# A change to a kernel

A Trainium2 kernel in raw Bass. Each change is traced through the code before it is run; then its result is given, and at the end why.

## The inputs

From the reference program:

~~~python
D_MODEL = 1024
BATCH = 1
SEQ = 256
DEPTH = 2
ATTN_HEAD_DIM = 64
ATTN_HEADS = D_MODEL // (2 * ATTN_HEAD_DIM)
ATTN_WIDTH = ATTN_HEADS * 2 * ATTN_HEAD_DIM
Q_BLOCK = 128
NUM_BUCKETS = 32
MAX_EXACT = NUM_BUCKETS // 2
MAX_DISTANCE = 128
SSD_D_INNER = 2 * D_MODEL
SSD_HEAD_DIM = 64
SSD_HEADS = SSD_D_INNER // SSD_HEAD_DIM
SSD_GROUPS = 4
SSD_D_STATE = 128
SSD_CONV = 4
SSD_CHUNK = 128
SSD_CONV_DIM = SSD_D_INNER + 2 * SSD_GROUPS * SSD_D_STATE
SSD_IN_DIM = 2 * SSD_D_INNER + 2 * SSD_GROUPS * SSD_D_STATE + SSD_HEADS
FFN_DIM = D_MODEL * 7 // 2
N_EXPERTS = 8
TOP_K = 2
NORM_EPS = 1e-6
kernel_name = "hybrid_diffattn_ssd_moe"
_drawn_inputs = setup_inputs
def setup_inputs(seed: int = 0) -> dict:
    key = jax.random.key(seed)
    ks = iter(jax.random.split(key, 40))
    n_even = (DEPTH + 1) // 2
    n_odd = DEPTH // 2
    def nrm(shape, scale):
        return jax.random.normal(next(ks), shape, jnp.float32) * scale
    def gain(shape):
        return 1.0 + nrm(shape, 0.02)
    dt0 = jnp.exp(jax.random.uniform(next(ks), (n_odd, SSD_HEADS), jnp.float32)
                  * (math.log(0.1) - math.log(0.001)) + math.log(0.001))
    dt_bias = dt0 + jnp.log(-jnp.expm1(-dt0))
    a_log = jnp.log(jax.random.uniform(next(ks), (n_odd, SSD_HEADS), jnp.float32, minval=1.0, maxval=16.0))
    return {
        "x": nrm((BATCH, SEQ, D_MODEL), 1.0),
        "rel_bias": nrm((NUM_BUCKETS, ATTN_HEADS), 0.5),
        "norm_mix": gain((DEPTH, D_MODEL)),
        "norm_ffn": gain((DEPTH, D_MODEL)),
        "attn_w_in": nrm((n_even, D_MODEL, 3 * ATTN_WIDTH), D_MODEL ** -0.5),
        "attn_q_gain": gain((n_even, ATTN_HEAD_DIM)),
        "attn_k_gain": gain((n_even, ATTN_HEAD_DIM)),
        "attn_lambda": nrm((n_even, 4, ATTN_HEAD_DIM), 0.1),
        "attn_subln": gain((n_even, 2 * ATTN_HEAD_DIM)),
        "attn_w_out": nrm((n_even, ATTN_WIDTH, D_MODEL), ATTN_WIDTH ** -0.5),
        "ffn_w_gate": nrm((n_even, D_MODEL, FFN_DIM), D_MODEL ** -0.5),
        "ffn_w_up": nrm((n_even, D_MODEL, FFN_DIM), D_MODEL ** -0.5),
        "ffn_w_down": nrm((n_even, FFN_DIM, D_MODEL), FFN_DIM ** -0.5),
        "ssd_w_in": nrm((n_odd, D_MODEL, SSD_IN_DIM), D_MODEL ** -0.5),
        "ssd_conv_w": nrm((n_odd, SSD_CONV, SSD_CONV_DIM), SSD_CONV ** -0.5),
        "ssd_conv_b": nrm((n_odd, SSD_CONV_DIM), 0.02),
        "ssd_dt_bias": dt_bias,
        "ssd_a_log": a_log,
        "ssd_d": gain((n_odd, SSD_HEADS)),
        "ssd_norm": gain((n_odd, SSD_D_INNER)),
        "ssd_w_out": nrm((n_odd, SSD_D_INNER, D_MODEL), SSD_D_INNER ** -0.5),
        "moe_router": nrm((n_odd, D_MODEL, N_EXPERTS), D_MODEL ** -0.5),
        "moe_w_gate": nrm((n_odd, N_EXPERTS, D_MODEL, FFN_DIM), D_MODEL ** -0.5),
        "moe_w_up": nrm((n_odd, N_EXPERTS, D_MODEL, FFN_DIM), D_MODEL ** -0.5),
        "moe_w_down": nrm((n_odd, N_EXPERTS, FFN_DIM, D_MODEL), FFN_DIM ** -0.5),
    }
def setup_inputs(seed=0):
    import zlib
    import numpy as np
    out = dict(_drawn_inputs(seed))
    spreads = {}
    factors = {}
    for name, (base, spread) in spreads.items():
        noise = np.random.default_rng([zlib.crc32(name.encode()), seed]).standard_normal(out[name].shape)
        drawn = base * np.exp(spread * noise) if base else spread * noise
        out[name] = __import__('jax').numpy.asarray(drawn.astype(out[name].dtype))
    for name, factor in factors.items():
        out[name] = (out[name] * factor).astype(out[name].dtype)
    return out
~~~

## The kernel

This version passes the check below. Parts that the changes do not touch are left out, as marked.

~~~python
import math
from contextlib import ExitStack
import numpy as np
import concourse.bass as bass
from concourse import mybir
F32 = mybir.dt.float32
F32R = mybir.dt.float32r
I32 = mybir.dt.int32
ALU = mybir.AluOpType
ACT = mybir.ActivationFunctionType
AX_X = mybir.AxisListType.X
P = 128
D = 1024
KD = D // P
T = 256
TT = T // P
# ... lines 17 to 25 left out
E = 8
SLOTS = 96
PASSES = 3
JOBS = E * PASSES
# ... lines 30 to 34 left out
RING = 7
# ... lines 36 to 38 left out
SLOT = 4096
# ... lines 40 to 47 left out
NORM_MIX, NORM_FFN, CONV_B, SSD_NORM, SUBLN, Q_GAIN, K_GAIN = 0, 16, 32, 56, 72, 73, 74
# ... lines 49 to 85 left out
class Chain:
    def __init__(self, eng, sem):
        self.eng, self.sem, self.n = eng, sem, 0
    def link(self, ins):
        self.n += 1
        ins.then_inc(self.sem, 1)
        self.eng.wait_ge(self.sem, self.n)
class Banks:
    def __init__(self, full, free, tile_end):
        self.full, self.free, self.tile_end = full, free, tile_end
        self.count, self.fulls = [0] * 8, [0] * 8
        self.at = {}
    def plan(self, name, bank, tile=None):
        self.at[name] = (bank, self.count[bank], self.fulls[bank], tile)
        self.count[bank] += 1
        self.fulls[bank] += tile is None
    def claim(self, pe, name):
        b, k = self.at[name][:2]
        if k:
            pe.wait_ge(self.free[b], k)
    def finish(self, ins, name):
        assert self.at[name][3] is None
        ins.then_inc(self.full[self.at[name][0]], 1)
    def ready(self, eng, name):
        b, _, k, tile = self.at[name]
        if tile:
            self.tile_end(eng, tile)
        else:
            eng.wait_ge(self.full[b], k + 1)
    def release(self, ins, name):
        ins.then_inc(self.free[self.at[name][0]], 1)
    def released(self, eng, name):
        b, k = self.at[name][:2]
        eng.wait_ge(self.free[b], k + 1)
# ... lines 120 to 154 left out
def hybrid_trunk(nc, x, rel_bias, norm_mix, norm_ffn, attn_w_in, attn_q_gain, attn_k_gain, attn_lambda,
# ... lines 156 to 161 left out
    ET = expert_tiles()
# ... lines 163 to 165 left out
    with ExitStack() as ctx:
        def sb(name, shape, dt=F32):
            return ctx.enter_context(nc.sbuf_tensor(name, shape, dt))
        def sem(name):
            return ctx.enter_context(nc.semaphore(name))
        cst = sb("cst", [P, NCONST])
        colA = sb("colA", [P, 96])
        colB = sb("colB", [P, 80])
        rows = sb("rows", [P, 2, P])
        dcol = sb("dcol", [P, 16])
        small = sb("small", [P, 64])
        rstd = sb("rstd", [P, T + TT])
        relb = sb("relb", [BUCKETS + 1, HEADS])
        flag = sb("flag", [P, 4], I32)
        tables = sb("tables", [P, 768])
# ... lines 181 to 191 left out
        HEAD = KD * T
        SLOT_AT = 4 * HEAD
        mem = sb("mem", [P, SLOT_AT + RING * SLOT])
        xT = mem[:, 0:HEAD].rearrange("p (k t) -> p k t", k=KD)
        hT = mem[:, HEAD:2 * HEAD].rearrange("p (k t) -> p k t", k=KD)
# ... lines 197 to 200 left out
        def carve(spec, region, at, end):
            got = []
            for shape in spec:
                n = int(np.prod(shape))
                v = region[:, at:at + n]
                if len(shape) > 1:
                    names = " ".join("abc"[:len(shape)])
                    v = v.rearrange(f"p ({names}) -> p {names}", **{"abc"[i]: s for i, s in enumerate(shape)})
                got.append(v)
                at += n
            assert at <= end, (at, end)
            return got
        LAYER = (mem, 2 * HEAD, SLOT_AT + 3 * SLOT)
        qT, kT, V, oT, bias, A, L, lam_in, st, sqb, rq = carve(
# ... lines 215 to 224 left out
        hankel = slot_mem(3)[:, TT * D:SLOT].rearrange("p (h t) -> p h t", h=HEADS)
        AT = slot_mem(3)[:, 0:HEADS * 384].rearrange("p (h n) -> p h n", h=HEADS)
        onehot, ubias = tables[0:BUCKETS + 1, 0:NDIST], tables[0:HEADS, 384:384 + NDIST]
# ... lines 228 to 239 stand in the diff
            if n == 0:
                eng.wait_ge(in_first[q], 16)
# ... lines 242 to 251 left out
        def C(name, n=P):
            a, b = CONSTS[name]
            return cst[0:n, a:b]
        bank = [ctx.enter_context(nc.psum_tensor(f"bank{b}", [P, 512], F32)) for b in range(8)]
        full = [sem(f"full{b}") for b in range(8)]
        free = [sem(f"free{b}") for b in range(8)]
# ... lines 258 to 261 left out
        B = Banks(full, free, dense_tile_end)
# ... lines 263 to 269 left out
        for at in range(28):
# ... lines 271 to 303 left out
        for g in range(GROUPS):
# ... lines 305 to 310 left out
            for half in range(2):
                B.plan(("y", g, half), 1 + half)
        for g in range(GROUPS):
# ... lines 314 to 325 stand in the diff
            J.plan(("g", c), c % 2), J.plan(("hidT", c), 6)
        J.plan(("gather", 0), 1), J.plan(("gather", 1), 3)
# ... lines 328 to 342 left out
        def job_claim(eng, name, job):
            b, k = J.at[name][:2]
            eng.wait_ge(free[b], job * USES[b] + (BASE[b] + k))
        def job_released(eng, name, job):
            b, k = J.at[name][:2]
            eng.wait_ge(free[b], job * USES[b] + (BASE[b] + k + 1))
# ... lines 349 to 352 left out
        def job_gathered(eng, job):
            for b in (1, 3):
                eng.wait_ge(free[b], job * USES[b] + BASE[b])
# ... lines 356 to 359 left out
        in_hankel, in_scratch, in_dt, in_router = sem("in_hankel"), sem("in_scratch"), sem("in_dt"), sem("in_router")
        dve_step, act_step = sem("dve_step"), sem("act_step")
        relb_set = sem("relb_set")
        sq_ready = sem("sq_ready")
        sum_ready = sem("sum_ready")
        in_ident, in_mix = sem("in_ident"), sem("in_mix")
        in_first = [sem(f"in_first{q}") for q in range(4)]
        qk_done = sem("qk_done")
# ... lines 368 to 373 stand in the diff
        qk_sq, qk_rstd = sem("qk_sq"), sem("qk_rstd")
        lam_dot, lam_exp, lam_ready = sem("lam_dot"), sem("lam_exp"), sem("lam_ready")
# ... lines 376 to 384 left out
        top_diff, top_exp, sel_ready, flag_ready = (sem(n) for n in ("top_diff", "top_exp", "sel_ready", "flag_ready"))
        place_ready = sem("place_ready")
        list_ready, this_ready = sem("list_ready"), sem("this_ready")
        in_h_rows, in_hrow = sem("in_h_rows"), sem("in_hrow")
        summed = sem("summed")
# ... lines 390 to 393 left out
        table_ready = sem("table_ready")
# ... lines 395 to 424 left out
        def _(sp):
# ... lines 426 to 442 left out
            sp.dma_start(lam_in, attn_lambda.rearrange("o a d -> o (a d)").broadcast_to([P, 4 * HD])).then_inc(in_lam, 16)
# ... lines 444 to 465 left out
            sp.wait_ge(flag_ready, 1)
# ... lines 467 to 472 left out
        def _(pool):
# ... lines 474 to 476 left out
            pool.dma_start(hankel[:, :, :],
                           bass.AP(scratch.tensor, 0, [[1, P], [512, HEADS], [1, T]])).then_inc(in_hankel, 16)
# ... lines 479 to 481 left out
            pool.dma_start(alog[:, 0, :], ssd_a_log[0:1, :].broadcast_to([P, SH])).then_inc(in_dt, 16)
            pool.dma_start(alog[:, 1, :], ssd_dt_bias[0:1, :].broadcast_to([P, SH])).then_inc(in_dt, 16)
            pool.dma_start(router[:, :, :], moe_router[0].rearrange("(k p) n -> p k n", p=P)).then_inc(in_router, 16)
            pool.wait_ge(in_dt, 48)
# ... lines 486 to 491 stand in the diff
                    s_ = sg[:, 2 * (c % 2) + hf, :].rearrange("p (a t) -> p a t", a=2)
                    nc.gpsimd.tensor_tensor(s_, s_, rstd[:, 0:T].unsqueeze(1).broadcast_to([P, 2, T]),
                                            ALU.mult).then_inc(gate_scaled, 1)
            def scale_z(g):
                for hf in range(2):
                    B.released(pool, ("z", g, hf))
# ... lines 498 to 503 stand in the diff
                if g >= 2:
                    B.ready(pool, ("state", g - 2))
# ... lines 506 to 511 left out
                for half in range(2):
                    B.released(pool, ("ab", g, half, 1))
                    nc.gpsimd.tensor_tensor(eC[:, half, :].rearrange("p (h l) -> p h l", l=P),
                                            eC[:, half, :].rearrange("p (h l) -> p h l", l=P),
# ... lines 516 to 527 stand in the diff
                pool.wait_ge(y_ready_e, 2 * (job + 2))
                if job:
                    pool.wait_ge(summed, 16 * (job + 1))
                pool.indirect_dma_start(out[0], bass.IndirectOffsetOnAxis(this_token, 0), ynat[0:SLOTS, :], None,
                                        compute_op=ALU.add).then_inc(summed, 16)
            def fetch_rows(job):
                pool.wait_ge(list_ready, job + 1)
# ... lines 535 to 544 left out
            pool.wait_ge(flag_ready, 1)
            more = pool.value_load(flag[0:1, 0:1], min_val=0, max_val=1)
            with pool.If(more > 0):
                jobs(E, JOBS)
                add_rows(JOBS - 1)
                pool.wait_ge(summed, 16 * (JOBS + 1))
                pool.wait_ge(in_hrow, 16 * JOBS)
            with pool.Else():
                add_rows(E - 1)
                pool.wait_ge(summed, 16 * (E + 1))
                pool.wait_ge(in_hrow, 16 * E)
        @block.tensor
        def _(pe):
            def mm(o, lhsT, rhs, start, stop, shared=False):
                return nc.tensor.matmul(o, lhsT, rhs, start=start, stop=stop, skip_group_check=shared)
# ... lines 560 to 580 left out
            def mean_of_sum(n):
# ... lines 582 to 585 left out
                mm(bank[b][:, 0:T], C("mean_d"), hT[:, 0, :], True, True)
# ... lines 587 to 599 stand in the diff
                    pe.wait_ge(h_lo, 4 * fresh + q + 1)
# ... lines 601 to 752 left out
                        B.finish(nc.tensor.transpose(bank[0][:, T:T + P], BT[:, g, 0:P], C("ident")), ("cb", g))
# ... lines 754 to 801 left out
            for g in range(GROUPS):
                B.claim(pe, ("y_ms", g))
                pe.wait_ge(y_sq, g + 1)
                for b in range(4):
                    last = mm(bank[4 + g][:, 0:T], C("mean_g"), zr[:, 4 * g + b, :], b == 0, b == 3)
# ... lines 807 to 863 stand in the diff
                    b = 1 + 2 * half
                    for q in range(4):
                        d = 4 * half + q
# ... lines 867 to 873 stand in the diff
                        if between:
# ... lines 875 to 896 left out
                def turn_hidden(c):
                    job_claim(pe, ("hidT", c), job)
                    pe.wait_ge(hid_ready, job * NC_F + (c + 1))
                    for j in range(4):
                        last = nc.tensor.transpose(bank[6][:, j * SLOTS:(j + 1) * SLOTS], ehid[0:SLOTS, j * P:(j + 1) * P],
                                                   cst[0:SLOTS, 0:SLOTS])
                    last.then_inc(full[6], 1)
# ... lines 904 to 909 stand in the diff
                    if c == 2:
                        job_claim(pe, "list", job)
                        pe.wait_ge(place_ready, job + 2)
                        slot_list().then_inc(full[7], 1)
                    if 0 < c < NC_F - 1:
                        down_chunk(c - 1)
                def finish_hidden(q):
                    if q == 2:
                        turn_hidden(NC_F - 1)
                    if q == 3:
                        job_claim(pe, ("gather", 0), job)
                        job_claim(pe, ("gather", 1), job)
# ... lines 922 to 928 stand in the diff
            with pe.If(more > 0):
                with pe.Fori(E, JOBS) as job:
                    job_body(job)
        @block.scalar
        def _(act):
            chain = Chain(act, act_step)
            fn = nc.scalar.activation
# ... lines 936 to 948 left out
            def squares(n):
                for b in range(4):
                    B.released(act, (SUMMED[n], b))
                    fn(hT[:, 2 * b:2 * b + 2, :], xT[:, 2 * b:2 * b + 2, :], ACT.Square).then_inc(sq_ready, 1)
            def token_rms(n, width):
                b = B.at["ms", n][0]
                B.ready(act, ("ms", n))
                act.wait_ge(in_const, 16)
                B.release(fn(rstd[:, 0:width], bank[b][:, 0:width], ACT.Ln, bias=C("eps")), ("ms", n))
                B.released(act, ("ms", n))
                fn(rstd[:, 0:width], rstd[:, 0:width], ACT.Exp, scale=-0.5).then_inc(rstd_ready, 1)
# ... lines 960 to 974 left out
            def copy_v(t):
                for tt in range(TT):
                    B.ready(act, ("v", 2 * t + tt))
                    act.wait_ge(rstd_ready, 1)
                    B.release(fn(V[:, tt, t * 512:(t + 1) * 512], bank[2 * t + tt][:, :], ACT.Identity,
                                 scale=rstd[:, T + tt:T + tt + 1]), ("v", 2 * t + tt))
            def attention(at):
# ... lines 982 to 1007 left out
                if at in SCORES_AT:
                    h = SCORES_AT[at]
                    act.wait_ge(logit_ready, h + 1)
                    for m in range(2):
                        for qb in range(2):
                            a, n = m * 384 + qb * P, P + qb * P
                            j = 2 * m + qb
                            last = fn(L[:, h % 2, a:a + n], L[:, h % 2, a:a + n], ACT.Exp,
                                      bias=st[:, h % 2, 4 + j:5 + j], accum_out=st[:, h % 2, 8 + j:9 + j])
# ... lines 1017 to 1042 left out
            def conv_first_tap(t, halves):
                for i in halves:
# ... lines 1045 to 1047 left out
                    for j in range(2):
                        blk = conv_block(i) + j
                        last = fn(cvb[:, i % 2, j * T:(j + 1) * T], xr[:, i % 2, j * T:(j + 1) * T], ACT.Identity,
                                  bias=colB[:, CONV_B + blk:CONV_B + blk + 1], scale=colA[:, 72 + blk:73 + blk])
# ... lines 1052 to 1117 left out
            for n, (kind, t) in enumerate(DT):
# ... lines 1119 to 1185 left out
                if n == 0:
                    act.wait_ge(lam_dot, 2)
                    fn(small[:, 22:24], small[:, 20:22], ACT.Exp).then_inc(lam_exp, 1)
# ... lines 1189 to 1196 left out
                if kind == "ssd_z":
                    core(t)
# ... lines 1199 to 1215 stand in the diff
                    nc.scalar.copy(hTg[:, 0, 4 * half:4 * half + 4, :], bank[1 + 2 * half][:, 0:4 * SLOTS])\
                        .then_inc(hg_hi, 1)
            def copy_result(job):
                act.wait_ge(w_used, job * 4 * NE + WQ)
                act.wait_ge(this_ready, job + 1)
# ... lines 1221 to 1232 stand in the diff
                        act.wait_ge(w_used, job * 4 * NE + (WQ + n - EXPERT_SPLITS + 1))
                        nc.scalar.copy(wsplit[:, EXPERT_BUFFER[n % EXPERT_SPLITS], 0, :].rearrange("p (k n) -> p k n", n=w.shape[2]),
                                       quarter(w, q)).then_inc(w_hi, 1)
                def hidden_hi(c):
                    job_ready(act, ("hidT", c), job)
                    nc.scalar.copy(ehidT[:, c % 2, 0, :, :], bank[6][:, 0:4 * SLOTS]).then_inc(hid_hi, 1)
                for tile in ET:
                    kind, c = tile
                    split(tile)
                    if kind == "up":
# ... lines 1243 to 1252 stand in the diff
            with act.If(more > 0):
                with act.Fori(E, JOBS) as job:
# ... lines 1255 to 1257 left out
        def _(dve):
            chain = Chain(dve, dve_step)
            link = chain.link
            V_ = nc.vector
            tt_, ts_, stt = V_.tensor_tensor, V_.tensor_scalar, V_.scalar_tensor_tensor
# ... lines 1263 to 1265 left out
            def bias_and_skip_tables():
                dve.wait_ge(in_const, 16)
                dve.wait_ge(in_misc, 16 * N_MISC)
                V_.memset(relb[BUCKETS:BUCKETS + 1, :], MASKED).then_inc(relb_set, 1)
                ts_(small[0:SH, 0:16], C("pair_of", SH), small[0:SH, 16:17], None, ALU.mult).then_inc(relb_set, 1)
            def lam_products():
                dve.wait_ge(in_lam, 16)
                for j in range(2):
                    V_.tensor_tensor_reduce(lam_in[:, 2 * j * HD:(2 * j + 1) * HD], lam_in[:, 2 * j * HD:(2 * j + 1) * HD],
                                            lam_in[:, (2 * j + 1) * HD:(2 * j + 2) * HD], 1.0, 0.0, ALU.mult, ALU.add,
                                            small[:, 20 + j:21 + j]).then_inc(lam_dot, 1)
                B.released(dve, "rowsB")
                link(ts_(small[:, 25:26], colB[:, Q_GAIN:Q_GAIN + 1], HD ** -0.5, None, ALU.mult))
                link(ts_(small[:, 26:27], colB[:, SUBLN:SUBLN + 1], 1.0 - LAMBDA_INIT, None, ALU.mult))
            def per_token(out, src):
# ... lines 1281 to 1292 stand in the diff
                              bank[b][:, :].rearrange("p (a t) -> p a t", a=2), ALU.add), (acc, b))
            GAIN_AT = (NORM_MIX, NORM_FFN, NORM_MIX + KD)
# ... lines 1295 to 1303 left out
            def sum_squares(n):
                dve.wait_ge(sq_ready, 4 * n + 4)
# ... lines 1306 to 1310 left out
            def split(n, q):
# ... lines 1312 to 1320 left out
                tt_(lo, quarter(w, q), hi.bitcast(F32), ALU.subtract).then_inc(w_lo, 1)
            def input_lo(tile, src):
                place, i = row_input(tile)
                dve.wait_ge(in_hi, i + 1)
                tt_(place[:, 1], src, place[:, 0].bitcast(F32), ALU.subtract).then_inc(in_lo, 1)
            def lam():
                dve.wait_ge(lam_exp, 1)
                link(tt_(small[:, 24:25], small[:, 23:24], small[:, 22:23], ALU.subtract))
                ts_(small[:, 24:25], small[:, 24:25], -LAMBDA_INIT, None, ALU.add).then_inc(lam_ready, 1)
            def attention(at):
                if at in RAW_SCALE_AT:
                    t = RAW_SCALE_AT[at]
                    dve.wait_ge(rstd_ready, 1)
# ... lines 1334 to 1527 left out
            for n, (kind, t) in enumerate(DT):
# ... lines 1529 to 1602 left out
                if kind == "ssd_z":
                    core(t)
                    if t == GROUPS - 1:
# ... lines 1606 to 1617 stand in the diff
            def best(v, oh_k, m_k, s_k):
                link(V_.tensor_reduce(m_k, v, AX_X, ALU.max))
# ... lines 1620 to 1623 left out
            oh1, oh2, sel, comb = (per_expert(oh[:, j, :]) for j in range(4))
            m1, m2, s1, s2 = (tw[:, 3 + j, 0:TT] for j in range(4))
            best(lg_, oh1, m1, s1)
# ... lines 1627 to 1634 stand in the diff
            token = C("token").unsqueeze(2).broadcast_to([P, TT, E])
            behind = per_expert(tw[:, 11, :])
            link(tt_(behind, bank[1][:, 2 * E:3 * E].unsqueeze(1).broadcast_to([P, TT, E]), token, ALU.add))
            stt(out=tmp, in0=ahead, scalar=2.0, in1=behind, op0=ALU.mult, op1=ALU.subtract)
            link(stt(out=behind, in0=ahead, scalar=-1.0, in1=behind, op0=ALU.mult, op1=ALU.add))
# ... lines 1640 to 1683 stand in the diff
                    dve.wait_ge(hg_hi, job * 2 + (half + 1))
                    b = 1 + 2 * half
                    o = hTg[:, :, 4 * half:4 * half + 4, :]
                    tt_(o[:, 1], bank[b][:, 0:4 * SLOTS].rearrange("p (k n) -> p k n", k=4), o[:, 0].bitcast(F32),
                        ALU.subtract).then_inc(free[b], 1)
            def take_list(job):
                dve.wait_ge(summed, job * 16 + 16)
                dve.wait_ge(list_ready, job + 1)
                V_.tensor_copy(this_token, next_token)
                V_.tensor_copy(this_weight, next_weight).then_inc(this_ready, 1)
# ... lines 1694 to 1709 stand in the diff
                        dve.wait_ge(w_hi, job * 4 * NE + (WQ + n + 1))
                        hi, lo = (wsplit[:, EXPERT_BUFFER[n % EXPERT_SPLITS], part, :].rearrange("p (k n) -> p k n", n=w.shape[2])
                                  for part in range(2))
                        tt_(lo, quarter(w, q), hi.bitcast(F32), ALU.subtract).then_inc(w_lo, 1)
                def hidden(c):
                    job_released(dve, ("g", c), job)
                    tile_finished(dve, ("up", c), job)
                    if c:
                        job_ready(dve, ("hidT", c - 1), job)
                    tt_(ehid[0:SLOTS, :], esg[0:SLOTS, c % 2, :], bank[2 + c % 2][0:SLOTS, :], ALU.mult)\
                        .then_inc(hid_ready, 1)
                def hidden_lo(c):
                    dve.wait_ge(hid_hi, job * NC_F + (c + 1))
                    tt_(ehidT[:, c % 2, 1, :, :], bank[6][:, 0:4 * SLOTS].rearrange("p (k n) -> p k n", k=4),
                        ehidT[:, c % 2, 0, :, :].bitcast(F32), ALU.subtract).then_inc(free[6], 1)
# ... lines 1725 to 1730 stand in the diff
                        take_list(job)
                        places(job + 1)
                    if tile == ("up", 3):
                        next_list(job)
                    if tile == ("gate", 1):
# ... lines 1736 to 1742 stand in the diff
                with dve.Fori(E, JOBS) as job:
                    job_body(job)
# ... lines 1745 to 1761 left out
~~~

## The check

Each version is built for the chip and then run in the instruction-level simulator with its race detector on. The run must end, and the outputs must be finite and agree with the reference within bounds. A version can fail by a data race, a semaphore race, a deadlock, NaN or inf, wrong values, a read of memory that it has not written, or a refusal by the build. The simulator fills memory that was never written with NaN and refuses most reads of bytes that still belong to an earlier tile.

## Change 1, to the kernel above

~~~diff
--- before.py
+++ after.py
@@ -228,12 +228,14 @@
         scratch = nc.dram_tensor("bias_by_distance", (HEADS, 512), F32).ap()
         h_rows = nc.dram_tensor("h_rows", (T, D), F32).ap()
         xnat, hnat = carve([(TT, D), (TT, D)], mem, 2 * HEAD, SLOT_AT)
-        ehid, esg, Pm, ynat = carve([(512,), (2, 512), (TT, SLOTS), (D,)], mem, 0, 2 * HEAD)
+        ehid, esg, Pm, ynat, gain_row = carve([(512,), (2, 512), (TT, SLOTS), (D,), (D,)], mem, 0, 2 * HEAD)
         hrow = hnat[:, 0, :]
         lg, oh, tw, rj, cj, router = carve(
-            [(TT, E), (4, TT * E), (12, TT * E), (TT, JOBS + 1), (TT, JOBS + 1), (KD, E)], tables, 0, 768)
+            [(TT, E), (4, TT * E), (12, TT * E), (TT, JOBS + 1), (TT, JOBS + 2), (KD, E)], tables, 0, 768)
         next_token, this_token = flag[0:SLOTS, 2:3], flag[0:SLOTS, 3:4]
         next_weight, this_weight = small[0:SLOTS, 41:42], small[0:SLOTS, 42:43]
+        next_rate, this_rate = small[0:SLOTS, 43:44], small[0:SLOTS, 44:45]
+        squared = small[:, 46:48]
         dense_in_slot = [sum(1 for n in range(1, ND) if DENSE_SLOT[n % DENSE_RING] == s) for s in range(RING)]
         def weights_landed(eng, n, q):
             slot = DENSE_SLOT[n % DENSE_RING]
@@ -314,12 +316,11 @@
             B.plan(("y_ms", g), 4 + g)
         for b in range(4):
             B.plan(("ssd_acc", b), b, ("ssd_out", 3) if b == 3 else None)
-        B.plan(("ms", 3), 4)
-        for i in range(4):
-            B.plan(("xnat", i), i)
-        for i in range(4):
-            B.plan(("hnat", i), 4 + i)
-        B.plan("logits", 0), B.plan("rank", 1), B.plan("list0", 7)
+        XNAT_BANK = {0: 5, 2: 6, 1: 7, 3: 0}
+        B.plan("logits", 4)
+        for i, b in XNAT_BANK.items():
+            B.plan(("xnat", i), b)
+        B.plan("rank", 1), B.plan("list0", 7)
         dense_uses = list(B.count)
         J = Banks(full, free, None)
         for c in range(NC_F):
@@ -368,6 +369,8 @@
         gate_silu_done, gate_scaled = sem("gate_silu_done"), sem("gate_scaled")
         wdt_ready = sem("wdt_ready")
         taps_done = sem("taps_done")
+        router_ready, in_gain_row, rows_ready = sem("router_ready"), sem("in_gain_row"), sem("rows_ready")
+        token_rate, rate_ready = sem("token_rate"), sem("rate_ready")
         z_scaled = sem("z_scaled")
         rstd_ready = sem("rstd_ready")
         h_ready = sem("h_ready")
@@ -486,6 +489,10 @@
             nc.gpsimd.tensor_tensor(wdt[:, :, :], wdt[:, :, :],
                                     colB[:, NORM_MIX + KD:NORM_MIX + 2 * KD].unsqueeze(2).broadcast_to([P, KD, SH]),
                                     ALU.mult).then_inc(wdt_ready, 1)
+            pool.wait_ge(in_router, 16)
+            nc.gpsimd.tensor_tensor(router[:, :, :], router[:, :, :],
+                                    colB[:, NORM_FFN + KD:NORM_FFN + 2 * KD].unsqueeze(2).broadcast_to([P, KD, E]),
+                                    ALU.mult).then_inc(router_ready, 1)
             for c in range(NC_F):
                 for hf in range(2):
                     pool.wait_ge(gate_silu_done, 2 * c + hf + 1)
@@ -498,6 +505,8 @@
                     z_ = zr[:, 4 * g + 2 * hf:4 * g + 2 * hf + 2, :]
                     nc.gpsimd.tensor_tensor(z_, z_, rstd[:, 0:T].unsqueeze(1).broadcast_to([P, 2, T]),
                                             ALU.mult).then_inc(z_scaled, 1)
+            pool.wait_ge(rstd_ready, 3)
+            pool.dma_start(gain_row[:, :], norm_ffn[1:2, :].broadcast_to([P, D])).then_inc(in_gain_row, 16)
             pool.wait_ge(w0_ready, 1)
             for g in range(GROUPS):
                 B.released(pool, ("xn", g, 0))
@@ -516,12 +525,15 @@
                                             CT[:, g, P:T].unsqueeze(1).broadcast_to([P, 4, P]),
                                             ALU.mult).then_inc(ce_ready, 1)
             scale_z(GROUPS - 1)
-            for i in range(4):
-                B.released(pool, ("hnat", i))
+            pool.wait_ge(in_gain_row, 16)
+            for i in XNAT_BANK:
+                B.released(pool, ("xnat", i))
+                at = (slice(None), i // 2, slice((i % 2) * 512, (i % 2 + 1) * 512))
+                nc.gpsimd.tensor_tensor(hnat[at], xnat[at], gain_row[:, (i % 2) * 512:(i % 2 + 1) * 512],
+                                        ALU.mult).then_inc(rows_ready, 1)
+            pool.dma_start(out[0].rearrange("(a p) n -> p a n", p=P), xnat[:, :, :]).then_inc(summed, 16)
+            pool.wait_ge(rows_ready, 4)
             pool.dma_start(h_rows.rearrange("(a p) n -> p a n", p=P), hnat[:, :, :]).then_inc(in_h_rows, 16)
-            for i in range(4):
-                B.released(pool, ("xnat", i))
-            pool.dma_start(out[0].rearrange("(a p) n -> p a n", p=P), xnat[:, :, :]).then_inc(summed, 16)
             pool.wait_ge(in_h_rows, 16)
             pool.wait_ge(summed, 16)
             def add_rows(job):
@@ -587,13 +599,6 @@
                 for tt in range(TT):
                     last = mm(bank[b][:, T + tt:T + tt + 1], hT[:, 0, tt * P:(tt + 1) * P], C("mean_d")[:, 0:1],
                               True, True)
-                B.finish(last, ("ms", n))
-            def mean_square(n):
-                B.claim(pe, ("ms", n))
-                for k in range(KD):
-                    if k % 2 == 0:
-                        pe.wait_ge(sq_ready, 4 * n + k // 2 + 1)
-                    last = mm(bank[4][:, 0:T], C("mean_d"), hT[:, k, :], k == 0, k == KD - 1)
                 B.finish(last, ("ms", n))
             def project(tile, banks, q, fresh=None):
                 if fresh is not None:
@@ -807,57 +812,53 @@
                 B.finish(last, ("y_ms", g))
             for g in range(GROUPS):
                 down("ssd_acc", ("ssd_out", g), g == 0, g == 3)
-            mean_square(3)
-            for i in range(4):
-                tt, half = i // 2, i % 2
-                B.claim(pe, ("xnat", i))
-                for b in range(4):
-                    last = nc.tensor.transpose(bank[i][:, b * P:(b + 1) * P], xT[:, 4 * half + b, tt * P:(tt + 1) * P],
-                                               C("ident"))
-                B.finish(last, ("xnat", i))
-            pe.wait_ge(in_router, 16)
-            B.claim(pe, "logits")
-            for k in range(KD):
-                pe.wait_ge(h_ready, k + 1)
+            for b in range(4):
+                B.released(pe, ("ssd_acc", b))
+                if b == 0:
+                    pe.wait_ge(router_ready, 1)
+                    B.claim(pe, "logits")
+                for k in (2 * b, 2 * b + 1):
+                    for tt in range(TT):
+                        last = mm(bank[4][:, tt * E:(tt + 1) * E], xT[:, k, tt * P:(tt + 1) * P], router[:, k, :],
+                                  k == 0 and tt == 0, k == KD - 1 and tt == TT - 1, True)
+                if b == 3:
+                    B.finish(last, "logits")
                 for tt in range(TT):
-                    last = mm(bank[0][:, tt * E:(tt + 1) * E], hT[:, k, tt * P:(tt + 1) * P], router[:, k, :],
-                              k == 0 and tt == 0, k == KD - 1 and tt == TT - 1, True)
-            B.finish(last, "logits")
-            for i in range(4):
-                tt, half = i // 2, i % 2
-                B.claim(pe, ("hnat", i))
-                for b in range(4):
-                    last = nc.tensor.transpose(bank[4 + i][:, b * P:(b + 1) * P],
-                                               hT[:, 4 * half + b, tt * P:(tt + 1) * P], C("ident"))
-                B.finish(last, ("hnat", i))
+                    i = 2 * tt + b // 2
+                    if b % 2 == 0:
+                        B.claim(pe, ("xnat", i))
+                    for k in (2 * b, 2 * b + 1):
+                        last = nc.tensor.transpose(bank[XNAT_BANK[i]][:, (k % 4) * P:(k % 4 + 1) * P],
+                                                   xT[:, k, tt * P:(tt + 1) * P], C("ident"))
+                    if b % 2:
+                        B.finish(last, ("xnat", i))
             B.claim(pe, "rank")
             pe.wait_ge(sel_ready, 1)
             sel = oh[:, 2, :]
-            mm(bank[1][:, 0:E], C("before"), sel[:, 0:E], True, True)
-            mm(bank[1][:, E:2 * E], C("ones"), sel[:, 0:E], True, False)
-            mm(bank[1][:, E:2 * E], C("before"), sel[:, E:2 * E], False, True)
+            mm(bank[1][:, 0:2 * E], C("before"), sel[:, 0:2 * E], True, False)
+            mm(bank[1][:, E:2 * E], C("ones"), sel[:, 0:E], False, True)
             mm(bank[1][:, 2 * E:3 * E], C("ones"), sel[:, 0:E], True, False)
             B.finish(mm(bank[1][:, 2 * E:3 * E], C("ones"), sel[:, E:2 * E], False, True), "rank")
             def gather_first():
                 pe.wait_ge(place_ready, 1)
                 for half in range(2):
                     b = 1 + 2 * half
+                    pe.wait_ge(rows_ready, 2 * half + 2)
                     for q in range(4):
                         d = 4 * half + q
                         for tt in range(TT):
                             last = mm(bank[b][:, q * SLOTS:(q + 1) * SLOTS], hnat[:, tt, d * P:(d + 1) * P],
                                       Pm[:, tt, :], tt == 0, tt == 1)
                     last.then_inc(full[b], 1)
-            for i in range(4):
-                B.released(pe, ("hnat", i))
             gather_first()
             def slot_list():
                 for tt in range(TT):
-                    last = mm(bank[7][0:SLOTS, 0:JOBS + 1], Pm[:, tt, :], cj[:, tt, :], tt == 0, tt == 1)
+                    last = mm(bank[7][0:SLOTS, 0:JOBS + 2], Pm[:, tt, :], cj[:, tt, :], tt == 0, tt == 1)
                 return last
-            pe.wait_ge(table_ready, 1)
-            B.claim(pe, "list0")
-            B.finish(slot_list(), "list0")
+            def first_list():
+                pe.wait_ge(table_ready, 1)
+                B.claim(pe, "list0")
+                B.finish(slot_list(), "list0")
             def turn_rows(job):
                 pe.wait_ge(in_hrow, job * 16 + 16)
                 for half in range(2):
@@ -867,7 +868,7 @@
                         last = nc.tensor.transpose(bank[b][:, q * SLOTS:(q + 1) * SLOTS],
                                                    hrow[0:SLOTS, d * P:(d + 1) * P], cst[0:SLOTS, 0:SLOTS])
                     last.then_inc(full[b], 1)
-            def job_body(job):
+            def job_body(job, first=False):
                 def split_products(tile, act, o, first, last_one, between=None):
                     m = EXPERT[tile]
                     for q in range(4):
@@ -904,6 +905,8 @@
                 job_gathered(pe, job)
                 for c in range(NC_F):
                     projected("gate", c, c % 2)
+                    if first and c == 0:
+                        first_list()
                     if c:
                         turn_hidden(c - 1)
                     projected("up", c, 2 + c % 2)
@@ -922,7 +925,8 @@
                         turn_rows(job)
                 down_chunk(NC_F - 2, finish_hidden)
                 down_chunk(NC_F - 1)
-            with pe.Fori(0, E) as job:
+            job_body(0, True)
+            with pe.Fori(1, E) as job:
                 job_body(job)
             pe.wait_ge(flag_ready, 1)
             more = pe.value_load(flag[0:1, 0:1], min_val=0, max_val=1)
@@ -1199,17 +1203,21 @@
                     if t == GROUPS - 1:
                         gate_silu(range(t))
                         gated_squares(range(t))
-            squares(3)
-            token_rms(3, T)
-            for i in range(4):
+            for i, b in XNAT_BANK.items():
                 B.ready(act, ("xnat", i))
-                B.release(nc.scalar.copy(xnat[:, i // 2, (i % 2) * 512:(i % 2 + 1) * 512], bank[i][:, :]), ("xnat", i))
-            for i in range(4):
-                B.ready(act, ("hnat", i))
-                B.release(nc.scalar.copy(hnat[:, i // 2, (i % 2) * 512:(i % 2 + 1) * 512], bank[4 + i][:, :]), ("hnat", i))
-            act.wait_ge(top_diff, 1)
-            fn(tw[:, 1, 0:TT], tw[:, 0, 0:TT], ACT.Exp).then_inc(top_exp, 1)
-            nc.scalar.preload_act_table(ACT.Silu)
+                B.release(nc.scalar.copy(xnat[:, i // 2, (i % 2) * 512:(i % 2 + 1) * 512], bank[b][:, :]), ("xnat", i))
+            for tt in range(TT):
+                B.released(act, ("xnat", 2 * tt))
+                B.released(act, ("xnat", 2 * tt + 1))
+                last = fn((esg[:, :, :].rearrange("p a n -> p (a n)"), ynat)[tt], xnat[:, tt, :], ACT.Square,
+                          accum_out=squared[:, tt:tt + 1])
+            chain.link(last)
+            chain.link(fn(squared, squared, ACT.Ln, bias=C("eps"), scale=1.0 / D))
+            fn(cj[:, :, JOBS + 1], squared, ACT.Exp, scale=-0.5).then_inc(token_rate, 1)
+            def second_weight():
+                act.wait_ge(top_diff, 1)
+                fn(tw[:, 1, 0:TT], tw[:, 0, 0:TT], ACT.Exp).then_inc(top_exp, 1)
+                nc.scalar.preload_act_table(ACT.Silu)
             def gathered(job):
                 for half in range(2):
                     gather_ready(act, half, job)
@@ -1221,12 +1229,14 @@
                 for half in range(2):
                     fn(ynat[0:SLOTS, half * 512:(half + 1) * 512], bank[4 + half][0:SLOTS, :], ACT.Identity,
                        scale=this_weight).then_inc(y_ready_e, 1)
-            def job_body(job):
+            def job_body(job, first=False):
                 def split(tile):
                     w = expert_landed(act, tile, job)
                     for q in range(4):
                         if tile == ET[0] and q == 1:
                             gathered(job)
+                        if first and tile == ET[0] and q == 2:
+                            second_weight()
                         if tile == ET[-1] and q == 2:
                             hidden_hi(NC_F - 1)
                         n = 4 * EXPERT[tile] + q
@@ -1243,10 +1253,14 @@
                         if c:
                             hidden_hi(c - 1)
                         tile_finished(act, ("gate", c), job)
-                        fn(esg[0:SLOTS, c % 2, :], bank[c % 2][0:SLOTS, :], ACT.Silu).then_inc(free[c % 2], 1)
+                        if c == 0:
+                            act.wait_ge(rate_ready, job + 1)
+                        fn(esg[0:SLOTS, c % 2, :], bank[c % 2][0:SLOTS, :], ACT.Silu, scale=this_rate)\
+                            .then_inc(free[c % 2], 1)
                     if tile == ("gate", 0):
                         copy_result(job)
-            with act.Fori(0, E) as job:
+            job_body(0, True)
+            with act.Fori(1, E) as job:
                 job_body(job)
             act.wait_ge(flag_ready, 1)
             more = act.value_load(flag[0:1, 0:1], min_val=0, max_val=1)
@@ -1281,12 +1295,6 @@
                 return tt_(out, src, rstd[:, 0:T].unsqueeze(1).broadcast_to([P, 2, T]), ALU.mult)
             def two(v):
                 return v.rearrange("p (a t) -> p a t", a=2)
-            def norm(n):
-                col = (NORM_MIX, NORM_FFN)[n % 2] + KD * (n // 2)
-                dve.wait_ge(rstd_ready, n + 1)
-                for k in range(KD):
-                    stt(out=hT[:, k, :], in0=xT[:, k, :], scalar=colB[:, col + k:col + k + 1], in1=rstd[:, 0:T],
-                        op0=ALU.mult, op1=ALU.mult).then_inc(h_ready, 1)
             def residual(acc, b):
                 B.ready(dve, (acc, b))
                 B.release(tt_(xT[:, 2 * b:2 * b + 2, :], xT[:, 2 * b:2 * b + 2, :],
@@ -1606,12 +1614,11 @@
                         gate(range(t))
             for b in range(4):
                 residual("ssd_acc", b)
-            norm(3)
             def per_expert(v):
                 return v.rearrange("p (t e) -> p t e", e=E)
             B.ready(dve, "logits")
             lg_ = lg[:, :, :]
-            B.release(V_.tensor_copy(lg_, bank[0][:, 0:TT * E].rearrange("p (t e) -> p t e", e=E)), "logits")
+            B.release(V_.tensor_copy(lg_, bank[4][:, 0:TT * E].rearrange("p (t e) -> p t e", e=E)), "logits")
             B.released(dve, "logits")
             order = C("rank_of").unsqueeze(1).broadcast_to([P, TT, E])
             tmp = per_expert(tw[:, 2, :])
@@ -1627,8 +1634,8 @@
             lg2 = per_expert(tw[:, 7, :])
             link(stt(out=lg2, in0=oh1, scalar=-3e38, in1=lg_, op0=ALU.mult, op1=ALU.add))
             best(lg2, oh2, m2, s2)
-            tt_(tw[:, 0, 0:TT], m2, m1, ALU.subtract).then_inc(top_diff, 1)
             tt_(sel, oh1, oh2, ALU.add).then_inc(sel_ready, 1)
+            link(tt_(tw[:, 0, 0:TT], m2, m1, ALU.subtract))
             B.ready(dve, "rank")
             dve.wait_ge(sel_ready, 1)
             ahead = bank[1][:, 0:2 * E].rearrange("p (t e) -> p t e", e=E)
@@ -1640,44 +1647,50 @@
             link(tt_(tmp, tmp, sel, ALU.mult))
             place = rj[:, :, 0:E]
             link(tt_(place, behind, tmp, ALU.add))
+            def places(job):
+                for tt in range(TT):
+                    last = ts_(Pm[:, tt, :], C("slot_no"), rj[:, tt, bass.ds(job, 1)], None, ALU.is_equal)
+                last.then_inc(place_ready, 1)
+            places(0)
             link(V_.tensor_reduce(tw[:, 0, E:E + 1], bank[1][:, 2 * E:3 * E], AX_X, ALU.max))
             B.release(ts_(flag[:, 0:1], tw[:, 0, E:E + 1], float(SLOTS), None, ALU.is_gt), "rank")
             B.released(dve, "rank")
             V_.tensor_copy(flag[:, 1:2], flag[:, 0:1]).then_inc(flag_ready, 1)
-            def places(job):
-                for tt in range(TT):
-                    last = ts_(Pm[:, tt, :], C("slot_no"), rj[:, tt, bass.ds(job, 1)], None, ALU.is_equal)
-                last.then_inc(place_ready, 1)
-            for i in range(4):
-                B.released(dve, ("hnat", i))
-            places(0)
-            dve.wait_ge(top_exp, 1)
-            w1, w2, den = tw[:, 8, 0:TT], tw[:, 9, 0:TT], tw[:, 10, 0:TT]
+            dve.wait_ge(token_rate, 1)
+            rate = cj[:, :, JOBS + 1]
+            tt_(tw[:, 0, 0:TT], tw[:, 0, 0:TT], rate, ALU.mult).then_inc(top_diff, 1)
             under = per_expert(tw[:, 7, :])
             for p in range(1, PASSES):
                 later = rj[:, :, p * E:(p + 1) * E]
                 link(ts_(under, place, float(p * SLOTS), float(T), ALU.is_lt, ALU.mult))
                 link(stt(out=later, in0=place, scalar=-float(p * SLOTS), in1=under, op0=ALU.add, op1=ALU.add))
             link(V_.memset(rj[:, :, JOBS:JOBS + 1], -1.0))
-            link(ts_(den, tw[:, 1, 0:TT], 1.0, None, ALU.add))
-            link(V_.reciprocal(w1, den))
-            link(tt_(w2, w1, tw[:, 1, 0:TT], ALU.mult))
-            link(tt_(comb, oh1, w1.unsqueeze(2).broadcast_to([P, TT, E]), ALU.mult))
-            link(tt_(tmp, oh2, w2.unsqueeze(2).broadcast_to([P, TT, E]), ALU.mult))
-            link(tt_(comb, comb, tmp, ALU.add))
-            for p in range(PASSES):
-                if p:
+            def weight_table():
+                dve.wait_ge(top_exp, 1)
+                w1, w2, den = tw[:, 8, 0:TT], tw[:, 9, 0:TT], tw[:, 10, 0:TT]
+                link(ts_(den, tw[:, 1, 0:TT], 1.0, None, ALU.add))
+                link(V_.reciprocal(w1, den))
+                link(tt_(w1, w1, rate, ALU.mult))
+                link(tt_(w2, w1, tw[:, 1, 0:TT], ALU.mult))
+                tt_(comb, oh1, w1.unsqueeze(2).broadcast_to([P, TT, E]), ALU.mult)
+                link(tt_(tmp, oh2, w2.unsqueeze(2).broadcast_to([P, TT, E]), ALU.mult))
+                link(tt_(comb, comb, tmp, ALU.add))
+                V_.tensor_copy(cj[:, :, 1:1 + E], comb)
+                for p in range(1, PASSES):
                     link(ts_(under, place, float(p * SLOTS), None, ALU.is_ge))
                     link(tt_(cj[:, :, 1 + p * E:1 + (p + 1) * E], comb, under, ALU.mult))
-                else:
-                    link(V_.tensor_copy(cj[:, :, 1:1 + E], comb))
-            V_.tensor_copy(cj[:, :, 0:1], C("token").unsqueeze(2)).then_inc(table_ready, 1)
-            V_.memset(this_weight, 0.0).then_inc(this_ready, 1)
-            B.ready(dve, "list0")
-            V_.tensor_copy(next_token, bank[7][0:SLOTS, 0:1])
-            B.release(V_.tensor_copy(next_weight, bank[7][0:SLOTS, 1:2]), "list0")
-            B.released(dve, "list0")
-            V_.tensor_copy(small[:, 31:32], small[:, 24:25]).then_inc(list_ready, 1)
+                V_.memset(this_weight, 0.0).then_inc(this_ready, 1)
+                V_.tensor_copy(cj[:, :, 0:1], C("token").unsqueeze(2)).then_inc(table_ready, 1)
+            def first_list():
+                B.ready(dve, "list0")
+                V_.tensor_copy(this_rate, bank[7][0:SLOTS, JOBS + 1:JOBS + 2]).then_inc(rate_ready, 1)
+                V_.tensor_copy(next_token, bank[7][0:SLOTS, 0:1])
+                B.release(V_.tensor_copy(next_weight, bank[7][0:SLOTS, 1:2]), "list0")
+                B.released(dve, "list0")
+                V_.tensor_copy(small[:, 31:32], small[:, 24:25]).then_inc(list_ready, 1)
+            def take_rate(job):
+                dve.wait_ge(list_ready, job + 1)
+                V_.tensor_copy(this_rate, next_rate).then_inc(rate_ready, 1)
             def gathered(job):
                 for half in range(2):
                     gather_ready(dve, half, job)
@@ -1694,16 +1707,20 @@
             def next_list(job):
                 job_ready(dve, "list", job)
                 dve.wait_ge(this_ready, job + 2)
+                dve.wait_ge(rate_ready, job + 1)
+                V_.tensor_copy(next_rate, bank[7][0:SLOTS, JOBS + 1:JOBS + 2])
                 V_.tensor_copy(next_token, bank[7][0:SLOTS, 0:1])
                 V_.tensor_copy(next_weight, bank[7][0:SLOTS, bass.ds(job + 2, 1)]).then_inc(free[7], 1)
                 job_released(dve, "list", job)
                 V_.tensor_copy(small[:, 31:32], small[:, 24:25]).then_inc(list_ready, 1)
-            def job_body(job):
+            def job_body(job, first=False):
                 def split(tile):
                     w = expert_landed(dve, tile, job)
                     for q in range(4):
                         if tile == ET[0] and q == 1:
                             gathered(job)
+                        if first and tile == ET[0] and q == 3:
+                            weight_table()
                         if tile == ET[-1] and q == 2:
                             hidden_lo(NC_F - 1)
                         n = 4 * EXPERT[tile] + q
@@ -1725,6 +1742,11 @@
                 for tile in ET:
                     kind, c = tile
                     split(tile)
+                    if tile == ET[0]:
+                        if first:
+                            first_list()
+                        else:
+                            take_rate(job)
                     if kind == "up" and c:
                         hidden_lo(c - 1)
                     if tile == ("up", 1):
@@ -1736,7 +1758,8 @@
                         hidden(0)
                     elif kind == "down" and c < NC_F - 1:
                         hidden(c + 1)
-            with dve.Fori(0, E) as job:
+            job_body(0, True)
+            with dve.Fori(1, E) as job:
                 job_body(job)
             more = dve.value_load(flag[0:1, 0:1], min_val=0, max_val=1)
             with dve.If(more > 0):
~~~

### Trace

1. Hunks in order.
 - Carving: `gain_row` of D words after `ynat` in `mem[0:2*HEAD]`; `cj` gains a column (JOBS+2); `next_rate`, `this_rate`, `squared` sit in `small` columns 43, 44, 46:48.
 - Bank plan: `ms 3` and `hnat` go; `logits` to bank 4; `xnat` to banks 5, 6, 7, 0.
 - Five semaphores are added.
 - Pool: router times gain, `gain_row` load, `hnat = xnat * gain_row`, two stores reordered.
 - PE: logits and transposes from xT, merged rank matmuls, `first_list` inside job 0.
 - ACT: xnat copies, squares, Ln, Exp, `second_weight`, Silu with `this_rate`.
 - DVE: `norm` goes, `places(0)` moves up, `weight_table`, `first_list`, `take_rate`, `next_list` with the rate.
 - Job 0 is peeled on PE, ACT and DVE.

2. Space. HEAD = 8*256 = 2048, so 2*HEAD = 4096 words. `ehid` 512, `esg` 1024, `Pm` 192, `ynat` 1024, `gain_row` 1024 sum to 3776, which fits. `tables`: lg 16, oh 64, tw 192, rj 2*25 = 50, cj 2*26 = 52, router 64 sum to 438, under 768. Router moves by two words, within the same table; the onehot and ubias overlay (0:384 and 384:768) was already shared. The late `router` load into this region is ordered by unprinted Pool lines, and router at 374:438 formerly began at 372, so both placements touch the same two overlays.

3. `gain_row` at words 2752:3776 overlays xT (0:2048) and hT (2048:4096). xT is words 0:2048. `ehid` 0:512, `esg` 512:1536, `Pm` 1536:1728, `ynat` 1728:2752. So `Pm`, `esg` and half of `ynat` lie over xT, and `gain_row` covers hT words 704:1728, i.e. k 2 to 6. Question: who still uses hT when `gain_row` lands? Pool waits `rstd_ready` 3. That is `token_rms(2)`, whose Ln waits ms 2, which PE finishes after reading hT[:,0] through `mean_d`. The old `norm(n)` wrote hT only for n that used it; with `norm` removed entirely, it was used only for n = 3, and h for the others comes through splitting. `squares(2)` writes all of hT before the sums, and `sum_squares(2)` on DVE folds into hT[:,0] before PE's mean. So after `rstd_ready` 3 hT is dead unless the SSD layer reuses that region. `squares(3)` is gone, and the LAYER carve begins at 2*HEAD. That closes hT.

4. ACT Square outputs: tt = 0 writes `esg` (words 512:1536, xT k 2 to 5), tt = 1 writes `ynat` (1728:2752, xT k 6 and 7 and hT). Question: can PE still be reading xT? ACT first waits `released` of xnat 2*tt and 2*tt+1. XNAT_BANK order is 0, 2, 1, 3; ACT has readied all four before the loop, and xnat 1 and 3 finish at b == 3 after the logits matmuls, in PE order. Xnat 3 is the last PE use of xT. DVE's xT writes precede via `released` of `ssd_acc`. That ordering also covers `Pm` at 1536:1728 (xT k 6): `places(0)` runs on DVE after `rank`.

5. Does `places(0)` wait for the xT transposes? It follows `B.ready(dve, "rank")`. Rank matmuls come on PE after all transposes, and PE completes in program order, so the full[1] increment implies the transposes are finished. Closed. Its Pm write needs `place` linked; it is.

6. Bank counts. `logits` on bank 4 claims after `y_ms 0` there; the ms 3 use went. Xnat 3 on bank 0 claims after `ssd_acc 0` (bank 0), released by `residual`. Xnat 0 on bank 5, 2 on 6, 1 on 7 claim y_ms 1 to 3. In `claim`, k counts earlier plans of that bank; `free` is a counter and every use releases once. The list0 plan on bank 7 comes after xnat 1. `rank` on bank 1 follows `ssd_acc 1`. `fulls` order on bank 7: xnat 1 then list0; PE issues them so. Then `BASE` derives from `dense_uses`, taken after all plans.

7. list0 now happens inside job 0. Bank 7 in job: `job_claim(pe,"list",job)` waits BASE[7], which includes list0's release, issued by DVE `first_list`. PE `first_list` claims list0 after gate 0 of job 0. It waits `table_ready`, set by DVE `weight_table` at q == 3 of gate 0's split. PE gate 0's products need w_lo for q = 3, issued after `weight_table`, so no cycle there. `weight_table` waits `top_exp`, from ACT `second_weight` at q == 2 of its split; that waits `top_diff`, which DVE issues before jobs. ACT at q == 1 runs `gathered(0)`, waiting PE's `gather_first`, which needs `rows_ready` 4 from Pool and place_ready 1. Pool's chain needs xnat releases and in_gain_row, all earlier. DVE's q == 1 `gathered` waits hg_hi. No cycle.

8. Expert slots: do weights reuse hankel/LAYER or `hnat` areas? hnat sits in 2*HEAD.. and is unchanged. Pool writes hnat and ACT writes xnat there earlier than before? xnat and hnat words 4096:8192 overlay qT, LAYER and the SSD buffers. The readers of `xsT` feeding `ssd_out` must be done. Xnat copies wait PE transposes, which follow all `down("ssd_acc")` in PE order. Closed.

9. Pool: hnat multiply reads xnat, after `released(xnat i)`. `summed` store issued after all four releases. `rows_ready` waits: half 0 needs 2 increments (i = 0, 2, both half 0), half 1 needs 4. Pool instructions are in sequence on one semaphore; each core shares its own partitions, and an increment marks full completion. Intermediate value 2 could be met by any two of the four only if completions were out of order; same-engine FIFO closes it. `hrow` overwriting hnat[:,0] by `fetch_rows` waits `list_ready`, which PE's gather 0 precedes: list_ready 1 now follows list0, which PE issues after `gather_first`. Also that overwrite must follow the h_rows store; Pool waits `in_h_rows`.

10. ACT `Square` of xnat reads only while Pool reads too; harmless. `gain_row` is read only by Pool. `ynat` scratch is written by ACT, then by `copy_result`, behind the `chain.link(last)`. `esg` scratch then is written by Silu on ACT; the `chain.link(last)` waits for the tt = 1 Square, and FIFO completion covers tt = 0. The `squared` reads follow the link. The Exp writes `cj[:, :, JOBS+1]`, a [P,2] view with stride 26, matched against `squared` [P,2].

11. Is `cj` fully written before `slot_list` reads 26 columns? Column 0 by token, 1:9 by p = 0, 9:25 by p = 1, 2, column 25 by ACT. JOBS = 24, so JOBS+1 = 25. Written. Ordering to PE: `token_rate` reaches DVE, then table_ready. `table_ready` sits on the last column-0 copy, behind a linked p = 2 product and an unlinked p = 0 copy, both earlier on DVE. The cj copy of p = 0 and its `comb` input are linked. The unlinked `tt_(comb, oh1, w1)` is followed by a linked tt_ into tmp, and the wait on that later instruction covers it.

12. `tw[:,0]` uses: `link(tt_(tw[:,0,0:TT]...))`; later `tw[:,0,E]` is a different column. `under` = tw 7 was lg2, finished. The product in place waits `token_rate`; ACT's Exp then waits top_diff. Silu(scale=this_rate): gate = rate * raw, up unscaled with rate folded in w1; softmax difference scaled by rate. w2 = w1*exp. Value is consistent. The rank's ordering by raw logits is unaffected by a positive rate.

13. Rank matmuls: `before` times sel[:,0:16] start; then `ones` accumulates on E:2E with start False: bits set by the first, so it adds. The third starts on 2E:3E, clearing bank bits, not data; the first groups are complete. Correct.

14. `this_rate`: `first_list` writes for job 0; ACT Silu c = 0 waits rate_ready job+1. `take_rate(job)` for job ≥ 1 overwrites this_rate after gate 0's split. Job job-1's last Silu at c = 6 is before ACT's splits of later tiles; DVE's w_lo of job's gate 0 waits w_hi from ACT's split in that job, issued later than the Silus. Closed. `next_rate`: take_rate waits `list_ready` job+1, issued by next_list(job-1), and increments rate_ready to job+1; `next_list(job)` waits that before overwriting. In `Fori(E, JOBS)` the second loop calls job_body(job) with first False.

15. Deadlock over `list_ready`: take_list(job) at up 1 waits summed job*16+16 and list_ready. `this_ready` begins 1 by memset inside `weight_table`; ACT copy_result(0) waits this_ready 1 after gate 0's split in ACT, reachable. But copy_result(0) reads ynat through bank 4 in a prior-job sense; its opening lines, left out, and `place_ready` counts are unchanged. Its waits use BASE[4], BASE[5], which include logits and xnat 0.
 `this_weight` memset and `summed`: Pool's add_rows for the first, dummy job needs this_token; it waits y_ready_e and reads `this_token` after `this_ready`... `add_rows(job)` is called with `y_ready_e >= 2*(job+2)`, so job 0 first waits 4; no dummy scatter occurs.

16. Pool's router multiply waits `in_router` and reads colB NORM_FFN+KD columns 24:32. Who orders colB for Pool? The preceding wdt multiply reads colB NORM_MIX columns 8:16, and its waits sit at the left-out lines 486 on. The semaphore in_router is no longer waited by PE; `router_ready` replaces it.

17. ACT's `C("eps")` needs in_const, waited earlier in token_rms. Eps bias with scale 1/D: Ln(sum/D + eps), correct. `squared` columns 46:48, 43, 44 in `small` have no visible other users; left-out lines cannot be seen.

18. No printed line fails. The riskiest access is the Square scratch over xT, closed by `B.released(act, ("xnat", ...))`; next is gain_row over hT, closed by `rstd_ready` 3. The forecast is that the version passes, with left-out uses of `small` and hT as the residue.

Verdict before the run: it passes the check (chance of passing: 73 in 100).

### Result

The version failed with a data race.

~~~text
PsumBankConflict: PSUM bank conflict (core 0): PE WRITE(bank1) and the earlier DVE READ(bank1) both use PSUM bank 1, partitions 0-31, and nothing orders them: the earlier instruction is DVE instruction #665 and engine PE is only synchronized with DVE instructions through #664.
Prior Instruction I-11743 : DVE TensorReduce out=[dt.float32@tables_set+88:[[768, 128], [1, 1]]] in=[dt.float32@bank1_set+16:[[512, 128], [1, 8]]] op=AluOpType.max axis=AxisListType.X  update:S[dve_step]++1
Current Instruction I-5905 :  PE Matmult wait:S[rows_ready]>=2 out=[dt.float32@bank1_set:[[512, 128], [1, 96]]] in=[dt.float32@mem_set+1536:[[36864, 128], [1, 96]], dt.float32@mem_set+6144:[[36864, 128], [1, 128]]] start_tensor_calc=True stop_tensor_calc=False tile_size=(128, 128) tile_position=(0, 0) 
~~~

## Trying a fix

The message sets a PE write of `bank1`, 96 columns from column 0, against DVE instruction #665, a `max` reduce of 8 columns from column 16. The write is the first product of `gather_first`; the read is the `tensor_reduce` of `bank[1][:, 2 * E:3 * E]`. The change moved `places(0)` in front of that reduce. PE therefore passes `place_ready` 1 knowing DVE only through #664, and `rows_ready` comes from Pool. Formerly `places(0)` followed `B.released(dve, "rank")`, which covered the read. PE must wait for the release of "rank", carried by the flag comparison behind the linked reduce. A wait in `gather_first` supplies it and keeps the moved `places(0)`. Half 1 needs nothing: bank 3 was last held by `("ssd_acc", 3)`, whose release PE already awaits.

~~~diff
--- before.py
+++ after.py
@@ -841,4 +841,5 @@
             B.finish(mm(bank[1][:, 2 * E:3 * E], C("ones"), sel[:, E:2 * E], False, True), "rank")
             def gather_first():
+                B.released(pe, "rank")
                 pe.wait_ge(place_ready, 1)
                 for half in range(2):
~~~

The release of "rank" is issued only after the linked reduce, so the gather can no longer meet a DVE read of bank 1. DVE reaches that release after "rank" is ready, without needing the gather, so no cycle appears, and no count changes. The remaining risk is a later fault in the peeled job 0, the list or the rates, or in left-out uses of `small`, none of which this run reached. Chance of passing: 80 in 100.

The patched version passed the check.

The run confirms the cause and the patch on the simulator; the patched version was not run on a chip. The wait cures the fault and keeps `places(0)` early, but the gather can no longer overlap the reduce and the flag comparison. The forecast's "none of which this run reached" is too wide: the failed run was past the attention and SSD layers, and `bias_and_skip_tables` reads `small[0:SH, 16:17]`, which no printed line fills, so a left-out use of `small` had been reached.

## Why change 1 failed

Within a 32-partition quadrant a PSUM bank is guarded as a whole: a TensorE write and another engine's read need an order even where the columns differ. Here they overlap as well, since columns 16 to 23 lie inside the 96 that are written. The run's message applies this rule, and the Trainium skill's PSUM page states it per bank and quadrant. Before the change `place_ready` carried that order, because `places(0)` stood behind `B.released(dve, "rank")`; `gather_first` never had a claim of its own.

A chip could meet the fault (not run): that page reports that a TensorE write and a VectorE read in one bank and quadrant at once raise an error and that the read mostly gets wrong data. If the matmul overwrote the counts before the reduce read them, `flag` could also be wrong.

The trace in hindsight. Step 6 stopped short: "`rank` on bank 1 follows `ssd_acc 1`" is true, but it looked at what preceded `rank`, not at what next wrote bank 1. Step 5 asked of the moved `places(0)` only whether its Pm write was safe, and step 7 listed `place_ready` 1 among `gather_first`'s needs without asking which DVE reads it still covers. The diff prints all that was needed. `job_gathered` comes only after `gather_first`, so it could not help.

Step 16 also closed the `colB` read by waits at "the left-out lines 486 on", but lines 486 to 491 stand in the diff and hold no wait for `colB`; what orders that read for Pool is not shown. Step 15 was wrong about `copy_result`: it is printed whole, it waits on `w_used` and `this_ready` and not on BASE[4] or BASE[5], and it writes `ynat` from banks 4 and 5. The sums of step 2 and the word ranges of step 3 recount correctly. Step 3 was wrong that `gain_row` overlays xT, since word 2752 lies past xT's end at 2048, and that half of `ynat` lies over xT: 320 of its 1024 words do. Step 11 calls the p = 0 copy into `cj` first unlinked and then linked: the code links its `comb` input but not the copy. Step 18's "No printed line fails" was false, since the moved `places(0)` and the unguarded gather are both printed. The trace named no second fault, and the patched version showed none.

To carry over. When a signalling instruction is moved earlier on its engine, list the accesses it used to follow, and check each consumer of that semaphore for a conflicting access to the same bytes, or any access to the same PSUM bank and quadrant, that nothing else orders.
